# A change to a kernel

A Trainium2 kernel in raw Bass. Each change is traced through the code before it is run; then its result is given, and at the end why.

## The inputs

From the reference program:

~~~python
D_MODEL = 1024
BATCH = 1
SEQ = 512
DEPTH = 1
CHUNK = 64
SSD_HEADS = 8
SSD_HEAD_DIM = 64
SSD_WIDTH = SSD_HEADS * SSD_HEAD_DIM
SSD_GROUPS = 2
SSD_STATE = 128
CONV_WIDTH = 4
XBC_WIDTH = SSD_WIDTH + 2 * SSD_GROUPS * SSD_STATE
HGRN_HEADS = 4
HGRN_HEAD_DIM = 128
HGRN_WIDTH = HGRN_HEADS * HGRN_HEAD_DIM
HGRN_BLOCK = 32
MIX_WIDTH = SSD_WIDTH + HGRN_WIDTH
IN_WIDTH = SSD_WIDTH + XBC_WIDTH + SSD_HEADS + 4 * HGRN_WIDTH
N_EXPERT_GROUPS = 4
EXPERTS_PER_GROUP = 4
N_EXPERTS = N_EXPERT_GROUPS * EXPERTS_PER_GROUP
TOP_K = 2
EXPERT_DIM = 256
EPS = 1e-6
kernel_name = "hymba_ssd_hgrn2_hmoe_trunk"
_drawn_inputs = setup_inputs
def setup_inputs(seed: int = 0) -> dict:
    key = jax.random.key(seed)
    ks = jax.random.split(key, 24)
    f32 = jnp.float32
    nrm = lambda k, shp, sc: jax.random.normal(k, shp, f32) * sc
    dt0 = jnp.exp(jax.random.uniform(ks[5], (DEPTH, SSD_HEADS), f32, math.log(1e-3), math.log(1e-1)))
    return {
        "x": nrm(ks[0], (BATCH, SEQ, D_MODEL), 1.0),
        "norm_mix_w": 1.0 + nrm(ks[1], (DEPTH, D_MODEL), 0.02),
        "w_in": nrm(ks[2], (DEPTH, D_MODEL, IN_WIDTH), D_MODEL ** -0.5),
        "conv_w": nrm(ks[3], (DEPTH, CONV_WIDTH, XBC_WIDTH), CONV_WIDTH ** -0.5),
        "conv_b": nrm(ks[4], (DEPTH, XBC_WIDTH), 0.02),
        "dt_bias": dt0 + jnp.log(-jnp.expm1(-dt0)),
        "a_log": jnp.log(jax.random.uniform(ks[6], (DEPTH, SSD_HEADS), f32, 1.0, 16.0)),
        "d_skip": 1.0 + nrm(ks[7], (DEPTH, SSD_HEADS), 0.1),
        "ssd_norm_w": 1.0 + nrm(ks[8], (DEPTH, SSD_WIDTH), 0.02),
        "hgrn_lb_logits": nrm(ks[9], (DEPTH, HGRN_WIDTH), 0.1),
        "hgrn_norm_w": 1.0 + nrm(ks[10], (DEPTH, HGRN_WIDTH), 0.02),
        "w_out": nrm(ks[11], (DEPTH, MIX_WIDTH, D_MODEL), MIX_WIDTH ** -0.5),
        "norm_ffn_w": 1.0 + nrm(ks[12], (DEPTH, D_MODEL), 0.02),
        "router_group": nrm(ks[13], (DEPTH, D_MODEL, N_EXPERT_GROUPS), D_MODEL ** -0.5),
        "router_expert": nrm(ks[14], (DEPTH, D_MODEL, N_EXPERTS), D_MODEL ** -0.5),
        "w_gate": nrm(ks[15], (DEPTH, N_EXPERTS, D_MODEL, EXPERT_DIM), D_MODEL ** -0.5),
        "w_up": nrm(ks[16], (DEPTH, N_EXPERTS, D_MODEL, EXPERT_DIM), D_MODEL ** -0.5),
        "w_down": nrm(ks[17], (DEPTH, N_EXPERTS, EXPERT_DIM, D_MODEL), EXPERT_DIM ** -0.5),
        "final_norm_w": 1.0 + nrm(ks[18], (D_MODEL,), 0.02),
    }
def setup_inputs(seed=0):
    import zlib
    import numpy as np
    out = dict(_drawn_inputs(seed))
    spreads = {}
    factors = {'ssd_norm_w': 3.103, 'hgrn_norm_w': 3.097, 'norm_ffn_w': 2.897, 'final_norm_w': 2.906}
    for name, (base, spread) in spreads.items():
        noise = np.random.default_rng([zlib.crc32(name.encode()), seed]).standard_normal(out[name].shape)
        drawn = base * np.exp(spread * noise) if base else spread * noise
        out[name] = __import__('jax').numpy.asarray(drawn.astype(out[name].dtype))
    for name, factor in factors.items():
        out[name] = (out[name] * factor).astype(out[name].dtype)
    return out
~~~

## The kernel

This version passes the check below. Parts that the changes do not touch are left out, as marked.

~~~python
from contextlib import ExitStack
import concourse.bass as bass
from concourse import mybir
ALU = mybir.AluOpType
ACT = mybir.ActivationFunctionType
AX_X = mybir.AxisListType.X
F32 = mybir.dt.float32
F32R = mybir.dt.float32r
BF16 = mybir.dt.bfloat16
F16 = mybir.dt.float16
I32 = mybir.dt.int32
U32 = mybir.dt.uint32
P = 128
UNIT = 2048
# ... lines 15 to 26 left out
    def link(self, ins):
        self.mark(ins)
        self.eng.wait_ge(self.sem, self.n)
    def sync(self, n=None):
        self.eng.wait_ge(self.sem, self.n if n is None else n)
def trunk(nc, x, norm_mix_w, w_units, w_dt, conv_w, conv_b, dt_bias, a_log, d_skip, ssd_norm_w, hgrn_lb_logits,
          hgrn_norm_w, norm_ffn_w, w_cols, w_router, w_gate_up, w_down, final_norm_w, out):
    _, T, D = x.shape
    TT = T // P
    KD = D // P
# ... lines 37 to 42 left out
    HH = HW // P
    GS = 2
# ... lines 45 to 47 left out
    NE = w_gate_up.shape[0]
    G = w_router.shape[1] // KD - NE
    EG = NE // G
    FE = w_gate_up.shape[3] // KD
    assert T == 512 and D == 1024 and XBC == SW + 2 * GS * P and HPG * P == 512 and FE == 256
    UC = UNIT // KD
# ... lines 54 to 58 left out
    units = [(kind, first[kind] + n * UC) for kind, n in
             (("f", 0), ("f", 1), ("x", 0), ("x", 1), ("q", 0), ("x", 2), ("q", 1), ("i", 0), ("i", 1), ("z", 0),
              ("x", 3), ("z", 1), ("g", 0), ("g", 1))]
    n_in = len(units)
    units += [("o", j * UC) for j in range(D // UC)]
    n_front = len(units)
    groups = []
    unit_end = []
    for kind, _ in units:
        groups += [(kind, {"f": "act", "i": "act", "x": "conv"}.get(kind, "dve"))] * 2
        unit_end.append(len(groups))
    def evacuated(g):
        who = groups[g][1]
        return who, sum(w == who for _, w in groups[:g + 1])
    n_in_groups = unit_end[n_in - 1]
    halves_out = [(n_in, 0), (n_in + 1, 0), (n_in, 1), (n_in + 1, 1)]
    halves_out += [(u, tp) for u in range(n_in + 2, n_front) for tp in range(2)]
# ... lines 76 to 81 stand in the diff
        unit_no.setdefault(kind, []).append(n)
    xgroup = [sum(groups[i][0] == "x" for i in range(g)) for g in range(len(groups))]
    U = unit_no
    order = [("dt", 0), ("unit", U["f"][0]), ("dt_tokens", 0), ("unit", U["f"][1]), ("cum", 0),
             ("unit", U["x"][0]), ("decay", 0), ("unit", U["x"][1]), ("keys", 0), ("conv_t", 0), ("conv_t", 1),
             ("unit", U["q"][0]), ("hg_decays", 0), ("conv_t", 2), ("conv_t", 3), ("unit", U["x"][2]),
# ... lines 88 to 100 left out
    SPL = 2
# ... lines 102 to 105 left out
    NL = G + NE
    YB = 2
    with ExitStack() as ctx:
# ... lines 109 to 113 left out
        wh = sb("wh", [P, SPL, UNIT], F32R)
        wl = sb("wl", [P, SPL, UNIT], F32R)
        acth = sb("acth", [P, KD * T], F32R)
        actl = sb("actl", [P, KD * T], F32R)
        bc = sb("bc", [P, D])
        Xf = sb("X", [P, HGB * HROW])
        X = Xf[:, 0:TT * D].rearrange("p (t n) -> p t n", t=TT)
        arena = sb("arena", [P, 22528])
        ident = sb("ident", [P, P])
# ... lines 123 to 128 left out
        cols = sb("cols", [P, 44])
# ... lines 130 to 132 left out
        dtw = sb("dtw", [P, KD * SH])
        dtw3 = dtw[:, :].rearrange("p (k n) -> p k n", k=KD)
        dtwb = sb("dtwb", [P, KD, 2, SH], F32R)
# ... lines 136 to 142 left out
        gate = sb("gate", [P, 2, 2 * UC])
        rt = sb("rt", [P, KD, G + NE])
        reset = sb("reset", [P, 2, T], BF16)
        rth = sb("rth", [P, KD, 2 * NL], F32R)
        turn2 = sb("turn2", [P, 2, UC], F32R)
        ofs = [0]
        def part(n):
            a = ofs[0]
            ofs[0] += n
            return arena[:, a:a + n]
# ... lines 153 to 168 left out
        S = part(W)
# ... lines 170 to 184 left out
        sz = X[:, :, 0:SW]
        xres = arena[:, TT * D:2 * TT * D].rearrange("p (t n) -> p t n", t=TT)
# ... lines 187 to 195 left out
        sqs = arena[:, ofs[0]:ofs[0] + TT * D]
# ... lines 197 to 199 left out
        turnh = [hidh[:, :], turn2[:, 0, :]]
        turnl = [hidl[:, :], turn2[:, 1, :]]
        onehot = gate[:, 0, :].bitcast(F16).rearrange("p (c t s) -> p c t s", c=2, t=TT)
        vals = part(TT * NE).bitcast(F16).rearrange("p (c t e) -> p c t e", c=2, t=TT)
        vals6 = part(TT * NE).bitcast(F16).rearrange("p (c t e) -> p c t e", c=2, t=TT)
        sil = part(FE)
        hid = part(FE)
        iota1 = part(P)
# ... lines 208 to 214 stand in the diff
        wcol = part(KD)
        rtw = part(KD * NL).rearrange("p (k n) -> p k n", k=KD)
        ss = part(TT * D // UC).rearrange("p (t u) -> p t u", t=TT)
        r4 = part(6 * TT * 4).rearrange("p (i t n) -> p i t n", i=6, t=TT)
        r1 = part(20 * TT).rearrange("p (i t) -> p i t", i=20)
        tf = part(2 * TT).rearrange("p (c t) -> p c t", c=2)
# ... lines 221 to 223 left out
        before = part(P // 2).bitcast(BF16)
# ... lines 225 to 233 left out
        def down_high(e):
            return wh[:, 0, :] if e == NE - 1 else wch
        def down_low(e):
            return wl[:, 0, :] if e == NE - 1 else wcl
# ... lines 238 to 243 left out
        bank = [ctx.enter_context(nc.psum_tensor(f"bank{i}", [P, 512], F32)) for i in range(8)]
# ... lines 245 to 267 left out
        grp = sem("grp")
        ev_act = sem("ev_act")
        ev_dve = sem("ev_dve")
# ... lines 271 to 312 left out
        lg_c = sem("lg_c")
# ... lines 314 to 318 left out
        h2_ok = sem("h2_ok")
        lg_mm = sem("lg_mm")
        sq_ok = sem("sq_ok")
        rs_ok = sem("rs_ok")
# ... lines 323 to 325 left out
        tk_ok = sem("tk_ok")
        tkh_ok = sem("tkh_ok")
        tkl_ok = sem("tkl_ok")
        rk_ok = sem("rk_ok")
        zero_ok = sem("zero_ok")
        asked = sem("asked")
        ge_in = sem("ge_in")
        ge_ok = sem("ge_ok")
        e2_in = sem("e2_in")
# ... lines 335 to 401 left out
        def split_by(eng, u):
            if u in pool_units:
                eng.wait_ge(wlp_ok, pool_units.index(u) + 1)
            else:
                eng.wait_ge(wl_ok, u + 1 - sum(n < u for n in pool_units))
        block = ctx.enter_context(nc.Block())
        @block.sync
        def _(sp):
            for tt in range(TT):
                sp.dma_start(X[:, tt, :], x[0, tt * P:(tt + 1) * P, :]).then_inc(x_in[tt], 16)
# ... lines 412 to 422 left out
            ):
                sp.dma_start(dst, src).then_inc(const_in, 16)
                n += 1
            assert n == CONSTS
            for u in range(2, n_front):
                if u == RAW:
                    sp.wait_ge(h_ok, TT)
                    sp.dma_start(bc[:, 0:SW], ssd_norm_w[0:1, :].broadcast_to([P, SW])).then_inc(mixw_in, 16)
                    sp.dma_start(bc[:, SW:SW + HW], hgrn_norm_w[0:1, :].broadcast_to([P, HW])).then_inc(mixw_in, 16)
# ... lines 432 to 435 left out
            sp.dma_start(xres, x[0].rearrange("(t p) n -> p t n", p=P)).then_inc(xres_in, 16)
            sp.wait_ge(yg_ok, TT)
            sp.dma_start(bc[:, :], norm_ffn_w[0:1, :].broadcast_to([P, D])).then_inc(bc2_in, 16)
            sp.dma_start(wcol, w_cols[:, KD:2 * KD]).then_inc(rt_in, 16)
# ... lines 440 to 489 left out
            sp.wait_ge(h2_ok, 2 * (n_front - n_in))
            sp.dma_start(bc[:, :], final_norm_w[None, :].broadcast_to([P, D])).then_inc(bc3_in, 16)
# ... lines 492 to 502 left out
        def _(pool):
# ... lines 504 to 534 left out
            gp.tensor_tensor(dtwb[:, :, 1, :], dtw3, dtwb[:, :, 0, :].bitcast(F32), ALU.subtract).then_inc(dtw_l, 1)
            def split_unit(u):
                pool.wait_ge(wh_ok, u + 1)
                gp.tensor_tensor(wl[:, u % SPL, :], raw[:, u % RAW, :], wh[:, u % SPL, :].bitcast(F32),
                                 ALU.subtract).then_inc(wlp_ok, 1)
            def weigh_gate(n, j):
                pool.wait_ge(ev_dve, evacuated(unit_end[U["g"][n]] - 2 + j)[1])
# ... lines 542 to 583 left out
            def split_a(step, e):
                b = e % A_SETS
                for h in range(2):
# ... lines 587 to 590 left out
                    gp.tensor_tensor(wl[:, 0, c], raw_a[b][:, c], wh[:, 0, c].bitcast(F32),
                                     ALU.subtract).then_inc(wla_ok, 1)
# ... lines 593 to 619 left out
            pool.wait_ge(h2_st, 16 * (n_front - n_in + 1))
# ... lines 621 to 629 left out
        def _(act):
# ... lines 631 to 633 left out
            def round_unit(u):
                act.wait_ge(raw_in[u % RAW], 16 * (u // RAW + 1))
                if u >= SPL:
                    act.wait_ge(grp, unit_end[u - SPL])
                sc.activation(wh[:, u % SPL, :], raw[:, u % RAW, :], ACT.Copy).then_inc(wh_ok, 1)
            def root(dst, sums, scale, e=0):
                return sc.activation(dst, sums, ACT.Sqrt, scale=scale, bias=eps[:, e:e + 1])
            def round_turned(done, tt, banks=None):
                for i in (2 * tt, 2 * tt + 1):
                    act.wait_ge(tr_ok, done + i + 1)
                    half = i % 2
                    src = bank[i if banks is None else banks[half]]
                    dst = acth[:, :].rearrange("p (k t) -> p k t", k=KD)[:, 4 * half:4 * half + 4, tt * P:(tt + 1) * P]
                    sc.activation(dst, src[:, :].rearrange("p (k t) -> p k t", k=4), ACT.Copy).then_inc(ah_ok, 1)
# ... lines 648 to 650 left out
            def mean_square(tt):
                act.wait_ge(x_in[tt], 16)
                ch.link(sc.activation(arena[:, tt * D:(tt + 1) * D], X[:, tt, :], ACT.Square,
                                      accum_out=st[:, 0, tt:tt + 1]))
                root(st[:, 2, tt:tt + 1], st[:, 0, tt:tt + 1], 1.0 / D).then_inc(std_ok, 1)
            for tt in range(TT):
                mean_square(tt)
                if tt == TT - 2:
                    act.wait_ge(dtw_in, 16)
                    sc.activation(dtwb[:, :, 0, :], dtw3, ACT.Copy).then_inc(dtw_h, 1)
# ... lines 661 to 668 left out
            for what, n in order:
                if what == "unit":
                    n, parts = n
                    kind, c = units[n]
                    for j in parts:
                        t2 = slice(2 * j, 2 * j + 2)
                        if kind == "f":
                            act.wait_ge(grp, g + 1)
# ... lines 677 to 680 left out
                        elif kind == "i":
                            act.wait_ge(grp, g + 1)
                            c0 = U["i"].index(n) * UC
                            sc.activation(v[:, t2, c0:c0 + UC], bank[g % 2][:, :].rearrange("p (t n) -> p t n", t=2),
                                          ACT.Copy).then_inc(ev_act, 1)
# ... lines 686 to 691 left out
                        elif kind in "gz":
                            k = gates
                            gates += 1
                            act.wait_ge(grp, g + 1)
                            if k >= 2:
                                act.wait_ge(ev_dve, used_gate[k - 2])
# ... lines 698 to 739 left out
                elif what == "hg_scores":
# ... lines 741 to 743 left out
                    dst = sct[:, i % 2, :].rearrange("p (h t) -> p h t", h=HH)
                    src = bank[4][:, :].rearrange("p (h t) -> p h t", h=HH)
                    sc.activation(dst[0:64, :, 64:128], src[0:64, :, 64:128], ACT.Copy)
                    sc.activation(dst[0:32, :, 32:64], src[0:32, :, 32:64], ACT.Copy)
                    sc.activation(dst[64:96, :, 96:128], src[64:96, :, 96:128], ACT.Copy)
                    sc.activation(ket, bank[2][:, :], ACT.Copy).then_inc(hg_sb, 1)
                elif what == "hg_out":
# ... lines 751 to 754 left out
                    sc.activation(sq, bank[5][:, :], ACT.Square).then_inc(hg_sq, 1)
                elif what == "conv_t":
# ... lines 757 to 759 left out
                    dst = xs[:, :, j * P:(j + 1) * P] if j < 4 else btok[:, :, (j - 4) * P:(j - 3) * P]
                    sc.activation(dst, src, ACT.Copy).then_inc(cv_ev, 1)
# ... lines 762 to 768 left out
                elif what == "gate":
# ... lines 770 to 772 left out
                    for gr in range(GS):
                        last = sc.activation(gsq[:, (n * GS + gr) * GW:(n * GS + gr + 1) * GW],
                                             X[:, n, gr * GW:(gr + 1) * GW], ACT.Square,
                                             accum_out=st[:, 3, 16 + n * GS + gr:17 + n * GS + gr])
# ... lines 777 to 788 left out
            def squares(s):
                u, tp = halves_out[s]
                act.wait_ge(ev_dve, evacuated(n_in_groups + s)[1])
                c = slice(units[u][1], units[u][1] + UC)
                for tt in (2 * tp, 2 * tp + 1):
                    n = (u - n_in) * TT + tt
                    last = sc.activation(sqs[:, n * UC:(n + 1) * UC], xres[:, tt, c], ACT.Square,
                                         accum_out=ss[:, tt, u - n_in:u - n_in + 1])
                return last
            def turned_high(s):
                for n in (2 * s, 2 * s + 1):
                    act.wait_ge(tk_ok, n + 1)
# ... lines 801 to 806 stand in the diff
                act.dma_start(h2_dram[:, c].rearrange("(t p) n -> p t n", p=P), X[:, :, c]).then_inc(h2_st, 16)
            def halves(which):
                return [slice(h * UNIT // 2, (h + 1) * UNIT // 2) for h in which]
            def round_a(r, e, which=(0, 1)):
                act.wait_ge(ra_in[e % A_SETS], set_uses(r, e, A_SETS) * 16)
                for c in halves(which):
                    sc.activation(wh[:, 0, c], raw_a[e % A_SETS][:, c], ACT.Copy).then_inc(wha_ok, 1)
            def round_b(r, e):
                act.wait_ge(rb_in[e % WSETS], set_uses(r, e, WSETS) * 16)
                for c in halves((0, 1)):
                    sc.activation(wh[:, 1, c], raw_b[e % WSETS][:, c], ACT.Copy).then_inc(whb_ok, 1)
            def round_c(r, base, e):
                if e == NE - 1:
                    act.wait_ge(gu_a, base + NE)
                else:
                    act.wait_ge(dn, (base + e) * 2 + 2)
                act.wait_ge(rc_in[e % WSETS], set_uses(r, e, WSETS) * 16)
                for c in halves((0, 1)):
# ... lines 825 to 835 stand in the diff
                    store_rows(u)
                turned_high(s)
                if s in (1, 2):
                    round_unit(n_in + 1 + s)
                elif s == 4:
                    act.wait_ge(grp, unit_end[n_in + 2])
                    round_a(0, 0)
            act.wait_ge(rs_ok, 1)
            root(st[:, 5, 0:TT], st[:, 0, 0:TT], 1.0 / D).then_inc(std_ok, 1)
# ... lines 845 to 851 stand in the diff
            sc.activation(r4[:, 1], r4[:, 0], ACT.Exp).then_inc(ge_ok, 1)
            act.wait_ge(e2_in, 1)
            sc.activation(r1[:, 4], r1[:, 5], ACT.Exp).then_inc(e2_ok, 1)
            ch.link(sc.activation(dec[:, 0, 0:1], ident[:, 0:1], ACT.Silu))
            def round_tokens(step, b):
                for h in range(2):
                    act.wait_ge(g_tr, step * 2 + (h + 1))
                    sc.activation(gth[b][:, h * 512:(h + 1) * 512], bank[2 + h][:, :], ACT.Copy).then_inc(gh_ok, 1)
# ... lines 860 to 863 left out
            def round_hidden(step, e):
                act.wait_ge(hid_tr, step + 1)
                sc.activation(hidden_high(e), bank[4][:, 0:FE], ACT.Copy).then_inc(hh_ok, 1)
            def act_expert(r, base, e, first_round):
# ... lines 868 to 888 left out
                sc.activation(ysb[e % YB][:, 0:512], bank[5][:, :], ACT.Copy).then_inc(y0_ok, 1)
                act.wait_ge(dn, step * 2 + 4)
                sc.activation(ysb[e % YB][:, 512:1024], bank[6][:, :], ACT.Copy).then_inc(y1_ok, 1)
# ... lines 892 to 910 left out
            ch.link(sc.activation(dec[:, 0, 0:1], ident[:, 0:1], ACT.Sqrt))
            for tt in range(TT):
                act.wait_ge(res_ok, tt + 1)
                ch.link(sc.activation(X[:, tt, :], late[tt], ACT.Square, accum_out=st[:, 0, tt:tt + 1]))
                root(st[:, 5, tt:tt + 1], st[:, 0, tt:tt + 1], 1.0 / D).then_inc(fsd_ok, 1)
        @block.vector
        def _(dve):
            ve = nc.vector
            ch = Chain(dve, dve_step)
            def rest_turned(done, tt, banks=None):
                for i in (2 * tt, 2 * tt + 1):
                    dve.wait_ge(ah_ok, done + i + 1)
# ... lines 923 to 925 left out
                    dst = actl[:, :].rearrange("p (k t) -> p k t", k=KD)[:, ks, tt * P:(tt + 1) * P]
                    hi = acth[:, :].rearrange("p (k t) -> p k t", k=KD)[:, ks, tt * P:(tt + 1) * P].bitcast(F32)
                    ve.tensor_tensor(dst, src[:, :].rearrange("p (k t) -> p k t", k=4), hi,
                                     ALU.subtract).then_inc(al_ok, 1)
            def split_unit(u):
                dve.wait_ge(wh_ok, u + 1)
                ve.tensor_tensor(wl[:, u % SPL, :], raw[:, u % RAW, :], wh[:, u % SPL, :].bitcast(F32),
                                 ALU.subtract).then_inc(wl_ok, 1)
# ... lines 934 to 959 left out
            weigh(0, slice(512, D)).then_inc(h_ok, 1)
            for tt in (1, 2):
                inverse_root(tt)
                weigh(tt, slice(0, D)).then_inc(h_ok, 1)
# ... lines 964 to 966 left out
            weigh(TT - 1, slice(0, D)).then_inc(h_ok, 1)
# ... lines 968 to 976 left out
            for what, n in order:
                if what == "unit":
# ... lines 979 to 983 left out
                    for j in parts:
# ... lines 985 to 987 left out
                        if kind == "q":
                            dve.wait_ge(grp, g + 1)
                            hd = U["q"].index(n) * 2 + j
                            ve.tensor_copy(q[:, :, hd * P:(hd + 1) * P],
                                           src[:, :].rearrange("p (t n) -> p t n", t=TT)).then_inc(ev_dve, 1)
                        elif kind == "x":
                            jj = xgroup[g]
                            dve.wait_ge(grp, g + 1)
# ... lines 996 to 1008 left out
                        elif kind in "gz":
# ... lines 1010 to 1012 left out
                            dst = (sg if kind == "g" else sz)[:, t2, c0:c0 + UC]
                            tanh = gate[:, (gates - 1) % 2, :].rearrange("p (t n) -> p t n", t=2)
                            ve.scalar_tensor_tensor(dst, tanh, 1.0, two, ALU.add, ALU.mult).then_inc(ev_dve, 1)
# ... lines 1016 to 1027 left out
                elif what == "dt":
# ... lines 1029 to 1033 left out
                    ve.tensor_tensor(lb[:, 0, :], cols[:, 40:44], cols[:, 40:44], ALU.subtract).then_inc(hc_ok, 1)
# ... lines 1035 to 1063 left out
                elif what == "cum":
# ... lines 1065 to 1069 left out
                    ve.tensor_tensor(sm[:, 14, :], sm[:, 11, :], sm[:, 10, :], ALU.subtract).then_inc(cum_ok, 1)
# ... lines 1071 to 1077 left out
                elif what == "hg_decays":
# ... lines 1079 to 1095 left out
                    ve.tensor_tensor(ke.rearrange("p (h t) -> p h t", h=HH),
                                     b3[:, :, P - 1:P].broadcast_to([P, HH, P]), b3, ALU.subtract).then_inc(hg_sub, 1)
                elif what == "hg_operands":
                    i = n
                    if i == 0:
                        dve.wait_ge(ev_dve, evacuated(unit_end[U["q"][1]] - 1)[1])
# ... lines 1102 to 1125 left out
                elif what == "hg_out":
# ... lines 1127 to 1132 left out
                    ve.tensor_copy(X[:, i, SW:SW + HW], bank[5][:, :]).then_inc(hg_ev, 1)
# ... lines 1134 to 1140 left out
                elif what == "ssd_scores":
# ... lines 1142 to 1153 left out
                    ch.link(ve.tensor_tensor(xdt.rearrange("p (h c) -> p h c", h=SH), x3,
                                             dtv.unsqueeze(2).broadcast_to([P, SH, SP]), ALU.mult))
                    ve.tensor_tensor(xw.rearrange("p (h c) -> p h c", h=SH), xdt.rearrange("p (h c) -> p h c", h=SH),
                                     sm[:, 14, i * SH:(i + 1) * SH].unsqueeze(2).broadcast_to([P, SH, SP]), ALU.mult)
                    dve.wait_ge(ss_exp, i + 1)
                    for gr in range(GS):
                        e3 = E[:, gr * 512:(gr + 1) * 512].rearrange("p (h t) -> p h t", h=HPG)
                        ins = ve.tensor_tensor(e3, bank[2][:, gr * P:(gr + 1) * P].unsqueeze(1).broadcast_to(
                            [P, HPG, P]), e3, ALU.mult)
                    ins.then_inc(ss_m, 1)
                elif what == "ssd_out":
                    i = n
                    if i == 0:
                        dve.wait_ge(ev_dve, evacuated(unit_end[U["z"][1]] - 1)[1])
# ... lines 1168 to 1170 left out
                    ch.link(ve.tensor_tensor(y3, xs[:, i, :].rearrange("p (h c) -> p h c", h=SH),
                                             bc8[:, 2, :].unsqueeze(2).broadcast_to([P, SH, SP]), ALU.mult))
                    dve.wait_ge(ss_y, i + 1)
                    ins = ve.tensor_tensor(yt, yt, bank[5][:, :], ALU.add)
                    if i:
                        ch.link(ins)
                        ve.tensor_tensor(xdt.rearrange("p (h c) -> p h c", h=SH),
                                         bank[6][:, :].rearrange("p (h c) -> p h c", h=SH),
                                         sm[:, 12, i * SH:(i + 1) * SH].unsqueeze(2).broadcast_to([P, SH, SP]),
# ... lines 1180 to 1186 left out
                    if i + 1 < TT:
                        dve.wait_ge(ss_h, i + 1)
                        ch.link(ve.tensor_tensor(hs.rearrange("p (h c) -> p h c", h=SH),
                                                 hs.rearrange("p (h c) -> p h c", h=SH),
                                                 sm[:, 13, i * SH:(i + 1) * SH].unsqueeze(2).broadcast_to([P, SH, SP]),
# ... lines 1192 to 1209 left out
            def turned_low(s):
                for n in (2 * s, 2 * s + 1):
                    dve.wait_ge(tkh_ok, n + 1)
                    ve.tensor_tensor(turnl[n % 2], bank[2 + n % 4][:, 0:UC], turnh[n % 2].bitcast(F32),
                                     ALU.subtract).then_inc(tkl_ok, 1)
            def add_residual(s):
                u, tp = halves_out[s]
                c, t2 = slice(units[u][1], units[u][1] + UC), slice(2 * tp, 2 * tp + 2)
                dve.wait_ge(grp, n_in_groups + s + 1)
                ve.tensor_tensor(xres[:, t2, c], bank[s % 2][:, :].rearrange("p (t n) -> p t n", t=2),
                                 xres[:, t2, c], ALU.add).then_inc(ev_dve, 1)
            def weigh_rows(s):
                u, tp = halves_out[s]
                c, t2 = slice(units[u][1], units[u][1] + UC), slice(2 * tp, 2 * tp + 2)
# ... lines 1224 to 1229 stand in the diff
            rest_turned(2 * TT, 3, turn_banks[3])
            dve.wait_ge(bc2_in, 16)
            dve.wait_ge(tr_ok, 4 * TT)
            weigh_rows(0)
            dve.wait_ge(rt_in, 32)
            ve.tensor_tensor(rtw, rt[:, :, :], wcol.unsqueeze(2).broadcast_to([P, KD, NL]),
                             ALU.mult).then_inc(rtw_ok, 1)
            add_residual(1)
            weigh_rows(1)
# ... lines 1239 to 1266 stand in the diff
                ch.link(ve.tensor_tensor(eq, scores, top.unsqueeze(3).broadcast_to(four), ALU.is_equal))
                ch.link(ve.tensor_tensor(w, eq, prio.unsqueeze(1).unsqueeze(1).broadcast_to(four), ALU.mult))
                ch.link(ve.tensor_reduce(wm, w, AX_X, ALU.max))
                ch.link(ve.tensor_tensor(hot, w, wm.unsqueeze(3).broadcast_to(four), ALU.is_equal))
            def scratch(a, n, m=1):
                return ysb[1][:, a:a + TT * n * m].rearrange("p (t n j) -> p t n j", t=TT, n=n)
            sets = 1 + G
            lgs = lg.rearrange("p t (n j) -> p t n j", n=sets)
            eqs, ws, hots = scratch(0, sets, EG), scratch(80, sets, EG), scratch(160, sets, EG)
            tops, wms = scratch(240, sets)[:, :, :, 0], scratch(260, sets)[:, :, :, 0]
            rest, hot2 = scratch(280, G, EG), scratch(344, G, EG)
# ... lines 1278 to 1285 stand in the diff
                ins = ve.tensor_tensor(r16[:, n].rearrange("p t (g j) -> p t g j", g=G),
# ... lines 1287 to 1292 stand in the diff
            pos = bank[6][:, 0:TT * NE].rearrange("p (t e) -> p t e", t=TT)
            for c in range(2):
                ins = ve.scalar_tensor_tensor(r16[:, 4 + c], pos, 1.0, r16[:, 1 + c], ALU.add, ALU.mult)
            ch.link(ins)
            ch.link(ve.tensor_reduce(slot, r16[:, 4:6], AX_X, ALU.add))
            def find_all():
                for c in range(2):
                    ve.tensor_tensor(onehot[:, c], iota1.unsqueeze(1).broadcast_to([P, TT, P]),
                                     slot[:, c].unsqueeze(2).broadcast_to([P, TT, P]),
# ... lines 1302 to 1308 left out
            find_all()
            ch.link(ve.tensor_reduce(rnd[:, 0:1], bank[6][:, TT * NE:TT * NE + NE], AX_X, ALU.max))
            ch.link(ve.tensor_scalar(rnd[:, 1:2], rnd[:, 0:1], float(CAP), 1.0, ALU.is_gt, ALU.add))
            tables(0)
            ve.tensor_tensor(r4[:, 2], ghot, tops[:, :, 1:], ALU.mult)
            ve.tensor_tensor(r4[:, 3], ghot, tops2, ALU.mult)
# ... lines 1315 to 1321 stand in the diff
                ins = ve.tensor_tensor(vals6[:, c], r16[:, 1 + c], tf[:, c].unsqueeze(2).broadcast_to([P, TT, NE]),
                                       ALU.mult)
            ins.then_inc(six_v, 1)
            for k in range(2, MOST):
                ch.link(ve.scalar_tensor_tensor(rnd[:, 1:2], rnd[:, 0:1], float(k * CAP), rnd[:, 1:2], ALU.is_gt,
                                                ALU.add))
            ve.tensor_copy(rounds, rnd[:, 1:2]).then_inc(routed, 1)
            def rest_tokens(step, b):
                for h in range(2):
                    c = slice(h * 512, (h + 1) * 512)
                    dve.wait_ge(gh_ok, step * 2 + (h + 1))
                    ve.tensor_tensor(gtl[b][:, c], bank[2 + h][:, :], gth[b][:, c].bitcast(F32),
                                     ALU.subtract).then_inc(gl_ok, 1)
            def split_b(step, e, h):
                c = slice(h * UNIT // 2, (h + 1) * UNIT // 2)
                dve.wait_ge(whb_ok, step * 2 + (h + 1))
                ve.tensor_tensor(wl[:, 1, c], raw_b[e % WSETS][:, c], wh[:, 1, c].bitcast(F32),
                                 ALU.subtract).then_inc(wlb_ok, 1)
            def split_c(step, e, h):
                c = slice(h * UNIT // 2, (h + 1) * UNIT // 2)
                dve.wait_ge(whc_ok, step * 2 + (h + 1))
                ve.tensor_tensor(down_low(e)[:, c], raw_c[e % WSETS][:, c], down_high(e)[:, c].bitcast(F32),
                                 ALU.subtract).then_inc(wlc_ok, 1)
# ... lines 1345 to 1348 left out
            def dve_expert(r, base, e, first_round):
# ... lines 1350 to 1354 left out
                ve.tensor_tensor(hidden_low(e), bank[4][:, 0:FE], hidden_high(e).bitcast(F32),
                                 ALU.subtract).then_inc(hl_ok, 1)
# ... lines 1357 to 1366 left out
            def dve_round(r, base, first_round=False):
# ... lines 1368 to 1383 left out
                c = slice(UNIT // 2, UNIT)
                dve.wait_ge(wha_ok, (base + 1) * 2 + 2)
                ve.tensor_tensor(wl[:, 0, c], raw_a[1][:, c], wh[:, 0, c].bitcast(F32), ALU.subtract).then_inc(wl1_ok, 1)
# ... lines 1387 to 1433 left out
        def _(pe):
            te = nc.tensor
            ak = acth[:, :].rearrange("p (k t) -> p k t", k=KD)
            al = actl[:, :].rearrange("p (k t) -> p k t", k=KD)
# ... lines 1438 to 1466 left out
            def unit(u, g, parts=(0, 1)):
                kind, _ = units[u]
                split_by(pe, u)
                uh = wh[:, u % SPL, :].rearrange("p (k n) -> p k n", k=KD)
                ul = wl[:, u % SPL, :].rearrange("p (k n) -> p k n", k=KD)
                for j in parts:
                    if g >= 2:
                        who, cnt = evacuated(g - 2)
                        pe.wait_ge({"act": ev_act, "dve": ev_dve, "conv": cv_acc}[who], cnt)
# ... lines 1476 to 1491 left out
                    ins.then_inc(grp, 1)
                    g += 1
                return g
            def constant_columns():
                pe.wait_ge(const_in, 16 * CONSTS)
                te.transpose(bank[3][:, 0:44], rows[0:44, :], ident[0:44, 0:44]).then_inc(cols_t, 1)
# ... lines 1498 to 1505 left out
            def first_unit():
                uh = wh[:, 0, :].rearrange("p (k n) -> p k n", k=KD)
                ul = wl[:, 0, :].rearrange("p (k n) -> p k n", k=KD)
                for th in range(2):
# ... lines 1510 to 1525 left out
                    for j in range(2):
# ... lines 1527 to 1529 left out
                        if th == 1:
                            ins.then_inc(grp, 1)
            g = 0
            scored = turned = 0
            for what, n in order:
# ... lines 1535 to 1575 left out
                elif what == "hg_out":
                    i = n
                    if i in (0, 2):
                        pe.wait_ge(ev_act, evacuated(unit_end[U["i"][1]] - 2 + i // 2)[1])
# ... lines 1580 to 1613 left out
                elif what == "ssd_scores":
# ... lines 1615 to 1623 left out
                    for gr in range(GS):
# ... lines 1625 to 1629 left out
                        te.matmul(bank[3 + gr][:, :], taken,
                                  ownb[:, i * SH + gr * HPG:i * SH + (gr + 1) * HPG].unsqueeze(2).broadcast_to(
                                      [3 * NC, HPG, P]), start=False, stop=True, skip_group_check=True)
                    for gr in range(GS):
                        t = slice(i * P, (i + 1) * P)
# ... lines 1635 to 1637 left out
                elif what == "ssd_out":
# ... lines 1639 to 1649 left out
                    for gr in range(GS if i else 0):
                        t = slice(i * P, (i + 1) * P)
# ... lines 1652 to 1659 left out
            def turn_rows(s):
                u, tp = halves_out[s]
                pe.wait_ge(ev_dve, evacuated(n_in_groups + s)[1])
                for n in (2 * s, 2 * s + 1):
                    k = 2 * (u - n_in) + n % 2
                    if n >= 4:
                        pe.wait_ge(tkl_ok, n - 3)
                    for h in range(2):
                        ins = te.transpose(bank[2 + n % 4][:, h * P:(h + 1) * P],
                                           xres[:, 2 * tp + h, k * P:(k + 1) * P], ident[:, :])
                    ins.then_inc(tk_ok, 1)
            def route(s):
                u, tp = halves_out[s]
                for n in (2 * s, 2 * s + 1):
                    k = 2 * (u - n_in) + n % 2
                    pe.wait_ge(tkh_ok, n + 1)
                    te.matmul(bank[6 + tp][0:2 * NL, 0:UC], rth[:, k, :], turnh[n % 2], start=(k == 0), stop=False)
                    pe.wait_ge(tkl_ok, n + 1)
                    ins = te.matmul(bank[6 + tp][0:2 * NL, 0:UC], rth[:, k, :], turnl[n % 2], start=False,
                                    stop=(k == KD - 1))
                    ins.then_inc(rk_ok, 1)
            def out_half(s):
                u, tp = halves_out[s]
                split_by(pe, u)
                uh = wh[:, u % SPL, :].rearrange("p (k n) -> p k n", k=KD)
                ul = wl[:, u % SPL, :].rearrange("p (k n) -> p k n", k=KD)
                who, cnt = evacuated(n_in_groups + s - 2)
                pe.wait_ge(ev_dve, cnt)
                for h in range(2):
                    tt = 2 * tp + h
                    t = slice(tt * P, (tt + 1) * P)
                    pe.wait_ge(al_ok, 2 * TT + 2 * tt + 2)
                    terms = []
                    for k in range(KD):
                        terms += [(ak[:, k, t], uh[:, k, :]), (ak[:, k, t], ul[:, k, :]), (al[:, k, t], uh[:, k, :])]
                    ins = products(bank[s % 2][:, h * UC:(h + 1) * UC], terms)
                    if s == 1 and h == 0:
                        turn_mixed(2)
                    elif s >= 2 and h == 0:
                        turn_rows(s - 1)
                        if s == 2:
                            pe.wait_ge(rtl_ok, 1)
                            route(0)
# ... lines 1703 to 1708 stand in the diff
            pe.wait_ge(al_ok, 2 * TT + 4)
# ... lines 1710 to 1729 stand in the diff
                dst = bank[6][:, tt * NE:(tt + 1) * NE]
                for t2 in range(tt):
                    ins = te.matmul(dst, onesb, mb[:, t2, :], start=(t2 == 0), stop=(tt == TT and t2 == TT - 1))
                if tt < TT:
                    te.matmul(dst, before, mb[:, tt, :], start=(tt == 0), stop=True)
            ins.then_inc(pos_mm, 1)
# ... lines 1736 to 1751 left out
            def turn_tokens(r, base, e):
# ... lines 1753 to 1755 left out
                for half in range(2):
                    for k in range(4):
                        ins = te.transpose(bank[2 + half][:, k * P:(k + 1) * P],
                                           hg[j][:, (4 * half + k) * P:(4 * half + k + 1) * P], ident[:, :])
                    ins.then_inc(g_tr, 1)
            def gate_up(b, slot, ks, first, last):
                kh = KD // 2
                uh = wh[:, slot, :].rearrange("p (k n) -> p k n", k=kh)
                ul = wl[:, slot, :].rearrange("p (k n) -> p k n", k=kh)
                for k in ks:
                    kt = slot * kh + k
                    ah, al_ = gth[b][:, kt * P:(kt + 1) * P], gtl[b][:, kt * P:(kt + 1) * P]
                    te.matmul(bank[b][:, :], ah, uh[:, k, :], start=(first and k == 0), stop=False)
                    te.matmul(bank[b][:, :], ah, ul[:, k, :], start=False, stop=False)
                    ins = te.matmul(bank[b][:, :], al_, uh[:, k, :], start=False, stop=(last and k == kh - 1))
# ... lines 1771 to 1785 left out
            def turn_hidden(step):
                pe.wait_ge(hid_ok, step + 2)
                pe.wait_ge(hl_ok, step + 1)
                for k in range(2):
                    ins = te.transpose(bank[4][:, k * P:(k + 1) * P], hid[:, k * P:(k + 1) * P], ident[:, :])
# ... lines 1791 to 1848 left out
    both = np.concatenate([sent["w_gate"][0], sent["w_up"][0]], axis=2)
# ... lines 1850 to 1864 left out
~~~

## The check

Each version is built for the chip and then run in the instruction-level simulator with its race detector on. The run must end, and the outputs must be finite and agree with the reference within bounds. A version can fail by a data race, a semaphore race, a deadlock, NaN or inf, wrong values, a read of memory that it has not written, or a refusal by the build. The simulator fills memory that was never written with NaN and refuses most reads of bytes that still belong to an earlier tile.

## Change 1, to the kernel above

~~~diff
--- before.py
+++ after.py
@@ -76,6 +76,7 @@
     for u in range(n_in, n_front):
         unit_end[u] = n_in_groups + halves_out.index((u, 1)) + 1
     pool_units = (0, 1, 11, n_in + 1)
+    last_half = len(halves_out) - 1
     turn_banks = ((3, 4), (2, 7), (3, 4), (6, 7))
     unit_no = {}
     for n, (kind, _) in enumerate(units):
@@ -208,7 +209,6 @@
         iotai = part(P).bitcast(I32)
         tokc = part(2 * TT).rearrange("p (t i) -> p t i", i=2)
         prio = part(EG)
-        lg = part(TT * (G + NE)).rearrange("p (t n) -> p t n", t=TT)
         lgf = ysb[0][0:2 * NL, 0:T]
         sel = part(NL)
         rs = part(4 * TT).rearrange("p (t n) -> p t n", n=4)
@@ -801,6 +801,19 @@
                     if n >= 2:
                         act.wait_ge(rk_ok, n - 1)
                     sc.activation(turnh[n % 2], bank[2 + n % 4][:, 0:UC], ACT.Copy).then_inc(tkh_ok, 1)
+            def last_turned_high(h):
+                for n in (2 * last_half, 2 * last_half + 1):
+                    act.wait_ge(tk_ok, n + 1 + 2 * h)
+                    act.wait_ge(rk_ok, n - 1)
+                    c = slice(h * P, (h + 1) * P)
+                    sc.activation(turnh[n % 2][:, c], bank[2 + n % 4][:, c], ACT.Copy).then_inc(tkh_ok, 1)
+            def last_squares(h):
+                u, tp = halves_out[last_half]
+                n = (u - n_in) * TT + 2 * tp + h
+                act.wait_ge(ev_dve, evacuated(n_in_groups + last_half)[1] + h)
+                return sc.activation(sqs[:, n * UC:(n + 1) * UC],
+                                     xres[:, 2 * tp + h, units[u][1]:units[u][1] + UC], ACT.Square,
+                                     accum_out=ss[:, 2 * tp + h, u - n_in:u - n_in + 1])
             def store_rows(u):
                 act.wait_ge(h2_ok, unit_end[u] - n_in_groups)
                 c = slice(units[u][1], units[u][1] + UC)
@@ -825,11 +838,12 @@
                     sc.activation(down_high(e)[:, c], raw_c[e % WSETS][:, c], ACT.Copy).then_inc(whc_ok, 1)
             act.wait_ge(rtw_ok, 1)
             sc.activation(rth[:, :, 0:NL], rtw, ACT.Copy).then_inc(rth_ok, 1)
-            last_half = len(halves_out) - 1
             for s, (u, tp) in enumerate(halves_out):
                 if s == last_half:
-                    turned_high(s)
-                    squares(s).then_inc(sq_ok, 1)
+                    last_turned_high(0)
+                    last_squares(0)
+                    last_turned_high(1)
+                    last_squares(1).then_inc(sq_ok, 1)
                     continue
                 squares(s)
                 if s in (2, 3, 5):
@@ -845,7 +859,7 @@
             store_rows(n_front - 1)
             act.wait_ge(rs_ok, 2)
             act.dma_start(h2_dram[:, D:HROW].rearrange("(t p) n -> p t n", p=P), rs).then_inc(h2_st, 16)
-            act.wait_ge(grp, unit_end[n_front - 1])
+            act.wait_ge(grp, unit_end[n_front - 1] + 1)
             round_b(0, 0)
             round_c(0, 0, 0)
             act.wait_ge(ge_in, 1)
@@ -1224,6 +1238,26 @@
                 dve.wait_ge(ev_dve, evacuated(n_in_groups + s)[1])
                 ve.tensor_tensor(X[:, t2, c], xres[:, t2, c],
                                  bc[:, c].unsqueeze(1).broadcast_to([P, 2, UC]), ALU.mult).then_inc(h2_ok, 1)
+            u_last, tp_last = halves_out[last_half]
+            c_last = slice(units[u_last][1], units[u_last][1] + UC)
+            def last_turned_low(h):
+                for n in (2 * last_half, 2 * last_half + 1):
+                    dve.wait_ge(tkh_ok, n + 1 + 2 * h)
+                    c = slice(h * P, (h + 1) * P)
+                    ve.tensor_tensor(turnl[n % 2][:, c], bank[2 + n % 4][:, c], turnh[n % 2][:, c].bitcast(F32),
+                                     ALU.subtract).then_inc(tkl_ok, 1)
+            def last_residual(h):
+                row = xres[:, 2 * tp_last + h, c_last]
+                dve.wait_ge(grp, n_in_groups + last_half + 1 + h)
+                ve.tensor_tensor(row, bank[1 - h][:, 0:UC], row, ALU.add).then_inc(ev_dve, 1)
+            def last_weighed(h):
+                dve.wait_ge(ev_dve, evacuated(n_in_groups + last_half)[1] + h)
+                return ve.tensor_tensor(X[:, 2 * tp_last + h, c_last], xres[:, 2 * tp_last + h, c_last], bc[:, c_last],
+                                        ALU.mult)
+            def copy_logits(tp, cols, done):
+                dve.wait_ge(rk_ok, done)
+                ve.tensor_copy(lgf[:, tp * UC + cols.start:tp * UC + cols.stop],
+                               bank[6 + tp][0:2 * NL, cols]).then_inc(lg_c, 1)
             dve.wait_ge(xres_in, 16)
             add_residual(0)
             rest_turned(2 * TT, 2, turn_banks[2])
@@ -1239,28 +1273,28 @@
             dve.wait_ge(rth_ok, 1)
             ve.tensor_tensor(rth[:, :, NL:2 * NL], rtw, rth[:, :, 0:NL].bitcast(F32), ALU.subtract).then_inc(rtl_ok, 1)
             turned_low(0)
-            for s in range(2, len(halves_out)):
+            for s in range(2, last_half):
                 turned_low(s - 1)
                 add_residual(s)
-                if s + 1 < len(halves_out):
-                    weigh_rows(s)
+                weigh_rows(s)
                 if s in (2, 3):
                     split_unit(n_in + s)
+            last_residual(0)
+            turned_low(last_half - 1)
+            last_weighed(0)
+            last_turned_low(0)
             dve.wait_ge(moe_mem, 1)
-            for tp in range(2):
-                if tp == 1:
-                    turned_low(len(halves_out) - 1)
-                dve.wait_ge(rk_ok, 4 * (n_front - n_in) - 2 + 2 * tp)
-                ve.tensor_copy(lgf[:, tp * UC:(tp + 1) * UC], bank[6 + tp][0:2 * NL, 0:UC]).then_inc(lg_c, 1)
+            last_residual(1)
+            copy_logits(0, slice(0, UC), 2 * last_half)
+            last_turned_low(1)
+            copy_logits(1, slice(0, UC), 2 * last_half + 4)
             dve.wait_ge(sq_ok, 1)
             ve.tensor_reduce(st[:, 0, 0:TT], ss, AX_X, ALU.add).then_inc(rs_ok, 1)
-            weigh_rows(len(halves_out) - 1)
+            last_weighed(1).then_inc(h2_ok, 1)
             dve.wait_ge(std_ok, TT + 3)
             ve.reciprocal(rs[:, :, 0], st[:, 5, 0:TT]).then_inc(rs_ok, 1)
             dve.wait_ge(lg_mm, 1)
-            dve.wait_ge(rs_ok, 2)
-            ch.link(ve.tensor_tensor(lg, bank[2][:, 0:TT * NL].rearrange("p (t n) -> p t n", t=TT),
-                                     rs[:, :, 0:1].broadcast_to([P, TT, NL]), ALU.mult))
+            lg = bank[2][:, 0:TT * NL].rearrange("p (t n) -> p t n", t=TT)
             def first_max(scores, top, hot, eq, w, wm, n):
                 four = [P, TT, n, EG]
                 ch.link(ve.tensor_reduce(top, scores, AX_X, ALU.max))
@@ -1278,8 +1312,6 @@
             tops2, wms2 = scratch(408, G)[:, :, :, 0], scratch(424, G)[:, :, :, 0]
             first_max(lgs, tops, hots, eqs, ws, wms, sets)
             ghot = hots[:, :, 0, :]
-            ve.tensor_tensor(r4[:, 0], lgs[:, :, 0, :], tops[:, :, 0:1].broadcast_to([P, TT, G]),
-                             ALU.subtract).then_inc(ge_in, 1)
             ch.link(ve.scalar_tensor_tensor(rest, hots[:, :, 1:, :], NEG, lgs[:, :, 1:, :], ALU.mult, ALU.add))
             first_max(rest, tops2, hot2, eqs[:, :, 1:, :], ws[:, :, 1:, :], wms2, G)
             for n, hot in ((1, hots[:, :, 1:, :]), (2, hot2)):
@@ -1287,6 +1319,9 @@
                                  ghot.unsqueeze(3).broadcast_to([P, TT, G, EG]), hot, ALU.mult)
             ch.link(ins)
             ve.tensor_tensor(mb, r16[:, 1], r16[:, 2], ALU.add).then_inc(m_ok, 1)
+            dve.wait_ge(rs_ok, 2)
+            ch.link(ve.tensor_tensor(r4[:, 0], lgs[:, :, 0, :], tops[:, :, 0:1].broadcast_to([P, TT, G]), ALU.subtract))
+            ve.tensor_tensor(r4[:, 0], r4[:, 0], rs[:, :, 0:1].broadcast_to([P, TT, G]), ALU.mult).then_inc(ge_in, 1)
             for c in range(2):
                 ve.tensor_tensor(vals[:, c], r16[:, 1 + c], tokc[:, :, 0:1].broadcast_to([P, TT, NE]), ALU.mult)
             dve.wait_ge(pos_mm, 1)
@@ -1315,7 +1350,8 @@
             ch.link(ve.tensor_tensor(r4[:, 5], wms2, wms[:, :, 1:], ALU.is_gt))
             ch.link(ve.tensor_tensor(r4[:, 4], ghot, r4[:, 5], ALU.mult))
             ch.link(ve.tensor_reduce(r1[:, 1:4], r4[:, 2:5], AX_X, ALU.add))
-            ve.tensor_tensor(r1[:, 5], r1[:, 2], r1[:, 1], ALU.subtract).then_inc(e2_in, 1)
+            ch.link(ve.tensor_tensor(r1[:, 5], r1[:, 2], r1[:, 1], ALU.subtract))
+            ve.tensor_tensor(r1[:, 5], r1[:, 5], rs[:, :, 0], ALU.mult).then_inc(e2_in, 1)
             ve.scalar_tensor_tensor(tf[:, 0], r1[:, 3], float(T), tokc[:, :, 0], ALU.mult, ALU.add)
             ch.link(ve.scalar_tensor_tensor(tf[:, 1], r1[:, 3], float(-T), tokc[:, :, 1], ALU.mult, ALU.add))
             for c in range(2):
@@ -1703,6 +1739,42 @@
                 ins.then_inc(grp, 1)
                 if s >= 2:
                     route(s - 1)
+            def turn_last(h):
+                pe.wait_ge(ev_dve, evacuated(n_in_groups + last_half)[1] + h)
+                u, tp = halves_out[last_half]
+                for n in (2 * last_half, 2 * last_half + 1):
+                    k = 2 * (u - n_in) + n % 2
+                    pe.wait_ge(tkl_ok, n + 1 if h else n - 3)
+                    te.transpose(bank[2 + n % 4][:, h * P:(h + 1) * P], xres[:, 2 * tp + h, k * P:(k + 1) * P],
+                                 ident[:, :]).then_inc(tk_ok, 1)
+            def route_last(h):
+                u, tp = halves_out[last_half]
+                for n in (2 * last_half, 2 * last_half + 1):
+                    k = 2 * (u - n_in) + n % 2
+                    dst = bank[6 + tp][0:2 * NL, h * P:(h + 1) * P]
+                    pe.wait_ge(tkh_ok, n + 1 + 2 * h)
+                    te.matmul(dst, rth[:, k, :], turnh[n % 2][:, h * P:(h + 1) * P], start=False, stop=False)
+                    pe.wait_ge(tkl_ok, n + 1 + 2 * h)
+                    te.matmul(dst, rth[:, k, :], turnl[n % 2][:, h * P:(h + 1) * P], start=False,
+                              stop=(h == 1 and k == KD - 1)).then_inc(rk_ok, 1)
+            def out_last():
+                u, tp = halves_out[last_half]
+                split_by(pe, u)
+                uh = wh[:, u % SPL, :].rearrange("p (k n) -> p k n", k=KD)
+                ul = wl[:, u % SPL, :].rearrange("p (k n) -> p k n", k=KD)
+                for h in range(2):
+                    pe.wait_ge(ev_dve, evacuated(n_in_groups + last_half - 2 + h)[1])
+                    t = slice((2 * tp + h) * P, (2 * tp + h + 1) * P)
+                    for k in range(KD):
+                        for j, (a, b) in enumerate(((ak, uh), (ak, ul), (al, uh))):
+                            ins = te.matmul(bank[1 - h][:, 0:UC], a[:, k, t], b[:, k, :], start=(k == 0 and j == 0),
+                                            stop=(k == KD - 1 and j == 2))
+                        if h and k == KD // 2:
+                            turn_last(0)
+                    ins.then_inc(grp, 1)
+                    if h == 0:
+                        turn_rows(last_half - 1)
+                route(last_half - 1)
             out_half(0)
             out_half(1)
             pe.wait_ge(ss_ev, TT)
@@ -1710,20 +1782,22 @@
             turn_mixed(3)
             pe.wait_ge(al_ok, 2 * TT + 6)
             turn_rows(0)
-            for s in range(2, len(halves_out)):
+            for s in range(2, last_half):
                 out_half(s)
+            out_last()
             pe.sem_inc(dn, 2)
-            def sum_logits(tp):
-                pe.wait_ge(lg_c, tp + 1)
-                for tt in (2 * tp, 2 * tp + 1):
-                    ins = te.matmul(bank[2][:, tt * NL:(tt + 1) * NL], lgf[:, tt * P:(tt + 1) * P], sel[0:2 * NL, :],
-                                    start=True, stop=True)
-                return ins
-            turn_rows(len(halves_out) - 1)
-            pe.wait_ge(tkl_ok, 4 * (n_front - n_in) - 3)
-            sum_logits(0)
-            route(len(halves_out) - 1)
-            sum_logits(1).then_inc(lg_mm, 1)
+            def sum_logits(tt, done):
+                pe.wait_ge(lg_c, done)
+                return te.matmul(bank[2][:, tt * NL:(tt + 1) * NL], lgf[:, tt * P:(tt + 1) * P], sel[0:2 * NL, :],
+                                 start=True, stop=True)
+            turn_last(1)
+            route_last(0)
+            pe.wait_ge(tkl_ok, 2 * last_half + 1)
+            sum_logits(0, 1)
+            sum_logits(1, 1)
+            route_last(1)
+            sum_logits(2, 2)
+            sum_logits(3, 2).then_inc(lg_mm, 1)
             keep_warm(8)
             pe.wait_ge(m_ok, 1)
             for tt in range(TT + 1):
~~~

### Trace

**Step 1. Hunks in order.**
- `last_half` is hoisted. `halves_out` has 8 entries, so it is 7, with u=17 and tp=1.
- The SBUF `lg` (80 floats) is dropped from the arena, so the later parts move down 320 bytes.
- ACT: `last_turned_high(h)` and `last_squares(h)` replace `turned_high(7)` and `squares(7)`. They touch turnh, banks 4/5, tk_ok, rk_ok, tkh_ok, ev_dve, sq_ok.
- ACT: the grp wait before `round_b` becomes `unit_end[17] + 1`.
- DVE: new helpers for the last half, and reordered residual, weigh, low part and logit copies. They touch grp, ev_dve, tkh_ok, tkl_ok, rk_ok, lg_c, h2_ok, moe_mem.
- DVE: `lg` becomes a view of bank 2. The rs scale moves onto r4[:, 0] and r1[:, 5].
- PE: `turn_last`, `route_last`, `out_last` and a per-tile `sum_logits`. They touch banks 0 to 7.

**Step 2. Base counts.**
n_in=14, n_front=18, n_in_groups=28. The dve groups before the out units are q, z and g: 6 units of 2, so 12. Hence `evacuated(28+s)` is 13+s, and s=7 gives 20. `unit_end[17]` is 36.

**Step 3. out_last and grp.**
`out_half` 0 to 6 bring grp to 35. `out_last` increments after each h, to 36 and 37. `last_residual(h)` waits `n_in_groups + last_half + 1 + h`, which is 36 and 37.

Bank 1 (h=0) was last read by `add_residual(5)`, and PE waits ev_dve 18. Bank 0 (h=1) was last read by `add_residual(6)`, and PE waits 19. Each is the right count. The dropped al_ok wait was 16 for tt=3; `out_half(5)` has tp=1 and already waited for it. Slot 17%2=1 of wh/wl is reused by `round_b` after grp 37, and by `split_b` after whb_ok. Could 36 have let `round_b` overwrite weights? The `+ 1` in the ACT line closes that.

**Step 4. turn_last(0) inside h=1.**
At k==4 it waits ev_dve 20 and, for n=14 and 15, tkl_ok `n - 3`, that is 11 and 12. Bank 4 was last used by n=10 and bank 5 by n=11; `turned_low(5)` raises tkl_ok to exactly 11 and 12. ev_dve 20 is `last_residual(0)`, which needs only grp 36, already raised. The transposes go to banks 4/5 while the open group is in bank 0, so the bank-wide clearing stated by the Trainium skill's PSUM page does not reach that group. tk_ok becomes 15, 16.

**Step 5. Is there a cycle between PE, ACT and DVE?**
1. PE: h=0 products, grp 36, `turn_rows(6)` (needs ev_dve 19 and tkl 9, 10), h=1 products with `turn_last(0)`, grp 37, `route(6)`.
2. ACT: `turned_high(6)` needs tk 13, 14 and rk 11, 12 (`route(5)`, at the end of `out_half(6)`). Then `last_turned_high(0)` needs tk 15, 16 and rk 13, 14 (`route(6)`).
3. DVE: `last_residual(0)`, `turned_low(6)` (tkh 13, 14), `last_weighed(0)`, `last_turned_low(0)` (tkh 15, 16), moe_mem, `last_residual(1)` (grp 37).
4. PE: `turn_last(1)` needs ev_dve 21 and tkl 15, 16. Both precede it on DVE and need nothing later from PE.
5. `route_last(0)` needs tkh/tkl 15, 16. `sum_logits(0, 1)` needs lg_c 1 from `copy_logits(0)`, which needs rk 14.
6. ACT `last_turned_high(1)` needs tk 17, 18; DVE `last_turned_low(1)` needs tkh 17, 18; `route_last(1)` raises rk to 17, 18; `copy_logits(1)` waits 14+4=18.

Every wait points backwards. The producer of moe_mem is left out; its wait now precedes `last_residual(1)` rather than following the last residual. Nothing printed makes it depend on that.

**Step 6. Hazards on the halves.**
Could `turn_last(1)` write bank 4 while ACT or DVE still reads columns 0:128? It waits tkl_ok 15 for n=14, which follows the DVE read, itself after ACT's tkh 15. Bank 5 has 16. Then turnh[0] columns 128:256: their last reader is `route(6)` with n=12, and ACT waits rk 13. turnl follows tkh, so it is covered too. `route_last(0)` reads only columns 0:128, disjoint from the concurrent second-half write.

**Step 7. Accumulation in bank 7.**
The start came at n=4 (k=0), over columns 0:256. `route_last` adds to 0:128 and then 128:256 with `start=False`, so the bits are set and the sums are right. The only `stop=True` is on columns 128:256 at k=7. The code elsewhere passes `skip_group_check=True`, so a group check exists. Does it object to a narrower continuation, or to columns 0:128 read with no stop of their own? The Trainium skill gives last_mm no effect and ties clearing to the bank, but says nothing of this check. The suspicion stays a small open risk.

**Step 8. Logits left in PSUM.**
VectorE may take one PSUM tensor input. `tensor_reduce(top, scores)` has one. `eq` takes scores from PSUM and top from ysb scratch. `rest` takes hots from SBUF and lgs. r4[:, 0] takes lgs and tops. All are legal.

Who writes bank 2 before the last read, r4[:, 0]? `sum_logits` ends at lg_mm. PE then runs `keep_warm(8)`, whose body is left out; it already ran beside the old bank 2 read after the same lg_mm, so a write to that bank would have clashed there. The pos products use bank 6. `turn_tokens` writes bank 2 only after routing. The bodies between are left out, but the one-hot they would consume comes later on DVE. Bank 2's earlier reader, `turned_low(6)`, is covered by tkl 15.

**Step 9. Scaling.**
The factor rs is a positive reciprocal per row, so max and equality choices are the same unscaled. The group exponent gets (lgs − top)·rs and the expert exponent (r1[2] − r1[1])·rs, the same quantities as before. r1[:, 3] comes from `is_gt` on priorities and needs no scale. rs is written before, with `dve.wait_ge(rs_ok, 2)` ahead of both uses, and both in-place steps follow a `ch.link`.

**Step 10. Remaining counts.**
h2_ok: seven `weigh_rows` plus `last_weighed(1)` make 8, which `store_rows(17)` and SP expect; `last_weighed(0)` precedes it on a strict FIFO. `sq_ok` follows both squares on ACT. In ss the slots are n=14 and 15 with matching rows. lg_c reaches 2.

The arena shift puts sel, rs, wcol, rtw into bytes lg used to hold. Whether an earlier-phase buffer is live there rests on lines left out. Unseen waits on grp 36 or ev_dve 20 would now pass half a step early; the printed one was raised.

**Step 11. Weighing.**
No printed line yields a race, a cycle or a wrong number. The riskiest new access is the reuse of banks 4/5 by `turn_last(1)`, closed by `pe.wait_ge(tkl_ok, n + 1 if h else n - 3)`. Left over are the group check on bank 7, the arena shift and unseen waiters. The forecast is a pass, with a build or simulator objection to the split group as the likeliest miss.

Verdict before the run: it passes the check (chance of passing: 77 in 100).

### Result

The version passed the check. It also gave the right result on a Trainium2 chip.

## Why change 1 passed

A near version failed with a data race:

~~~text
PsumBankConflict: PSUM bank conflict (core 0): DVE READ(bank7) and the earlier PE WRITE(bank7) both use PSUM bank 7, partitions 0-31, and nothing orders them: the earlier instruction is PE instruction #1787 and engine DVE is only synchronized with PE instructions through #1784.
Prior Instruction I-6108 :  PE Matmult wait:S[tkh_ok]>=17 out=[dt.float32@bank7_set+128:[[512, 40], [1, 128]]] in=[dt.float32r@hidh_set+128:[[256, 128], [1, 128]], dt.float32r@rth_set+240:[[320, 128], [1, 40]]] start_tensor_calc=False stop_tensor_calc=False tile_size=(128, 64) tile_position=(0, 0) 
[cut]
~~~

From that version to this one:

~~~diff
--- before.py
+++ after.py
@@ -1288,6 +1288,5 @@
             copy_logits(0, slice(0, UC), 2 * last_half)
             last_turned_low(1)
-            copy_logits(1, slice(0, P), 2 * last_half + 2)
-            copy_logits(1, slice(P, UC), 2 * last_half + 4)
+            copy_logits(1, slice(0, UC), 2 * last_half + 4)
             dve.wait_ge(sq_ok, 1)
             ve.tensor_reduce(st[:, 0, 0:TT], ss, AX_X, ALU.add).then_inc(rs_ok, 1)
@@ -1799,5 +1798,5 @@
             route_last(1)
             sum_logits(2, 2)
-            sum_logits(3, 3).then_inc(lg_mm, 1)
+            sum_logits(3, 2).then_inc(lg_mm, 1)
             keep_warm(8)
             pe.wait_ge(m_ok, 1)
~~~

The fragile place is bank 7, where VectorE reads logits whose last addends TensorE accumulates in two column halves. `route_last(0)` writes columns 0:128 and `route_last(1)` writes 128:256.

`rk_ok` reaches 14 after seven full halves, 16 after `route_last(0)` and 18 after `route_last(1)`. Here `copy_logits(1, slice(0, UC), 2 * last_half + 4)` waits for 18, so no logits matmul into bank 7 is left when VectorE reads it.

The near version copied `slice(0, P)` on `2 * last_half + 2`, that is 16. The message names a PE write at `bank7_set+128` waiting on `tkh_ok` 17, which is the first matmul of `route_last(1)`. The DVE read is not printed by line. It is likely the `slice(0, P)` copy, since the other copy waited for 18. The columns are disjoint, yet the conflict was raised.

The rule comes from the message and from the Trainium skill's PSUM page: accesses by two engines must be ordered per bank and quadrant, not per address.

Before the change, one copy of all 256 logit columns after `rk_ok` 16, which was the final count at that time, gave the same protection. Banks 4 and 5 are kept apart by `pe.wait_ge(tkl_ok, n + 1 if h else n - 3)`.

The trace in hindsight. The forecast was right. Step 5 came closest, with "`copy_logits(1)` waits 14+4=18", but it used that count against a cycle only. No step asked whether VectorE reads bank 7 during a write to its other columns, and step 11 ranked banks 4/5 as riskiest.

Step 10 is false in "In ss the slots are n=14 and 15": n indexes `sqs`; the `ss` elements are [2, 3] and [3, 3].

The pass settles, for the build and simulator, step 7's group check and step 10's arena shift and unseen waiters. The correct chip result adds that the values came out right there. Step 8's account of `keep_warm(8)` and later bank 2 writers, and step 5's remark on `moe_mem`, rested on left-out lines.

To carry over. When an accumulation in one PSUM bank is split by columns, check that any other engine's read of finished columns is ordered against every other matmul into that bank and quadrant, not only against those that wrote the columns read.
